# A change to a kernel

A Trainium2 kernel in raw Bass. Each change is traced through the code before it is run; then its result is given, and at the end why.

## The inputs

From the reference program:

~~~python
D_MODEL = 1024
BATCH = 1
SEQ = 512
DEPTH = 1
D_FF = 2816
POOL_WIDTH = D_MODEL // 2
POOL_WINDOWS = (2, 4, 8, 16)
N_POOL_GROUPS = len(POOL_WINDOWS)
POOL_GROUP = POOL_WIDTH // N_POOL_GROUPS
HEAD_DIM = 64
N_HEADS = D_MODEL // HEAD_DIM
N_KV_HEADS = N_HEADS // 8
GQA_GROUP = N_HEADS // N_KV_HEADS
WINDOW = 128
BLOCK = 128
ATTN_WIDTH = N_HEADS * HEAD_DIM
KV_WIDTH = N_KV_HEADS * HEAD_DIM
N_BRANCHES = 2
IN_WIDTH = POOL_WIDTH + ATTN_WIDTH + 2 * KV_WIDTH + N_BRANCHES * D_MODEL
RMS_EPS = 1e-6
kernel_name = "hybrid_pool_swa_sink_macaron_layer"
_drawn_inputs = setup_inputs
def setup_inputs(seed: int = 0) -> dict:
    key = jax.random.key(seed)
    ks = jax.random.split(key, 24)
    f32 = jnp.float32
    def nrm(k, shape, fan_in):
        return jax.random.normal(k, shape, f32) * (fan_in ** -0.5)
    def gain(k, shape):
        return jnp.ones(shape, f32) + 0.02 * jax.random.normal(k, shape, f32)
    return {
        "x": jax.random.normal(ks[0], (BATCH, SEQ, D_MODEL), f32),
        "ffn1_norm": gain(ks[1], (D_MODEL,)),
        "ffn1_w_gate": nrm(ks[2], (D_MODEL, D_FF), D_MODEL),
        "ffn1_w_up": nrm(ks[3], (D_MODEL, D_FF), D_MODEL),
        "ffn1_w_down": nrm(ks[4], (D_FF, D_MODEL), D_FF),
        "mix_norm": gain(ks[5], (D_MODEL,)),
        "w_in": nrm(ks[6], (D_MODEL, IN_WIDTH), D_MODEL),
        "pool_w": nrm(ks[7], (N_POOL_GROUPS, POOL_GROUP, POOL_GROUP), POOL_GROUP),
        "pool_scale": gain(ks[8], (POOL_WIDTH,)),
        "w_pool_out": nrm(ks[9], (POOL_WIDTH, D_MODEL), POOL_WIDTH),
        "q_norm": gain(ks[10], (HEAD_DIM,)),
        "k_norm": gain(ks[11], (HEAD_DIM,)),
        "sinks": 0.5 * jax.random.normal(ks[12], (N_HEADS,), f32),
        "w_attn_out": nrm(ks[13], (ATTN_WIDTH, D_MODEL), ATTN_WIDTH),
        "gate_bias": 0.01 * jax.random.normal(ks[14], (N_BRANCHES * D_MODEL,), f32),
        "w_out": nrm(ks[15], (D_MODEL, D_MODEL), D_MODEL),
        "ffn2_norm": gain(ks[16], (D_MODEL,)),
        "ffn2_w_gate": nrm(ks[17], (D_MODEL, D_FF), D_MODEL),
        "ffn2_w_up": nrm(ks[18], (D_MODEL, D_FF), D_MODEL),
        "ffn2_w_down": nrm(ks[19], (D_FF, D_MODEL), D_FF),
    }
def setup_inputs(seed=0):
    import zlib
    import numpy as np
    out = dict(_drawn_inputs(seed))
    spreads = {}
    factors = {'ffn1_norm': 6.111,
     'mix_norm': 5.659,
     'pool_scale': 20.523,
     'q_norm': 45.022,
     'k_norm': 45.226,
     'sinks': 200.0,
     'gate_bias': 33.041,
     'ffn2_norm': 24.849}
    for name, (base, spread) in spreads.items():
        noise = np.random.default_rng([zlib.crc32(name.encode()), seed]).standard_normal(out[name].shape)
        drawn = base * np.exp(spread * noise) if base else spread * noise
        out[name] = __import__('jax').numpy.asarray(drawn.astype(out[name].dtype))
    for name, factor in factors.items():
        out[name] = (out[name] * factor).astype(out[name].dtype)
    return out
~~~

## The kernel

This version passes the check below. Parts that the changes do not touch are left out, as marked.

~~~python
from contextlib import ExitStack
import numpy as np
import concourse.bass as bass
from concourse import mybir
F32 = mybir.dt.float32
F32R = mybir.dt.float32r
ALU = mybir.AluOpType
ACT = mybir.ActivationFunctionType
P = 128
TOK = 512
D = 1024
DT = D // P
FF = 2816
FT = FF // P
# ... lines 15 to 21 left out
NB = TOK // BLK
EPS = 1e-6
MASKED = -1e30
SLOTS = 4
TILES = 8
UNIT = TILES * P
HALF = DT // 2
# ... lines 29 to 35 stand in the diff
U_DN1 = U_GU1 + 2 * PLAIN[0]
# ... lines 37 to 43 left out
U_WO = U_AO + DT
U_GU2 = U_WO + DT
# ... lines 46 to 69 left out
M_RINV = M_BIAS + 64
# ... lines 71 to 73 left out
M_HIGH = M_RAW + SLOTS * UNIT * 4
M_STAGE = M_HIGH + SLOTS * UNIT * 4
M_MOVING = M_STAGE + 12288
M_HID = M_MOVING + 15 * 4096
# ... lines 78 to 90 stand in the diff
        def put(name, shape, at, dt=F32):
            return nc.alloc_sbuf_tensor_at(name, shape, dt, offset=at)
        def sem(name):
            return ctx.enter_context(nc.semaphore(name))
# ... lines 95 to 98 left out
        rinv = put("rinv", [P, TOK], M_RINV)
# ... lines 100 to 115 left out
        head_cols = consts[:, C_HEADS:C_HEADS + P:HD]
# ... lines 117 to 133 stand in the diff
        at_low = (M_MOVING, M_MOVING + 8192, M_STAGE + 6144)
        ds = [put(f"down_sums_{k}", [P, 2, 4, P], o) for k, o in enumerate(at_low)]
        ds_l = [put(f"down_sums_low_{k}", [P, 2, 4, P], o, F32R) for k, o in enumerate(at_low)]
# ... lines 137 to 139 left out
        def blocks(name, a, s31, s2, a22, s4, high_a, high_s31, high_s2, high_a22, high_s4):
            wide, one = [P, UNIT], [P, UNIT // 2]
            return dict(
                a=put(name + "_a1", wide, a), a_l=put(name + "_a1_low", wide, a, F32R),
                s31=[put(f"{name}_s31_{q}", wide, o) for q, o in enumerate(s31)],
                s31_l=[put(f"{name}_s31_low_{q}", wide, o, F32R) for q, o in enumerate(s31)],
# ... lines 146 to 148 left out
                s4_l=[put(f"{name}_s4_low_{q}", one, o, F32R) for q, o in enumerate(s4)],
# ... lines 150 to 157 left out
        gate_w = blocks("gate", m, (m + 4096, m + 8192), m + 12288, m + 14336, (m + 16384, m + 18432),
                        m + 20480, m + 24576, m + 28672, m + 30720, m + 32768)
# ... lines 160 to 215 left out
        psum = ctx.enter_context(nc.psum_tensor("psum", [P, 8, TOK], F32))
# ... lines 217 to 223 left out
        unit_used = sem("unit_used")
# ... lines 225 to 252 left out
        u_scaled = sem("u_blocks_scaled")
        ts_summed = sem("moving_sums_done")
        moving_high = sem("moving_blocks_high")
        moving_low = sem("moving_blocks_low")
# ... lines 257 to 262 stand in the diff
        pooled_ready = sem("pooled_ready")
# ... lines 264 to 305 left out
        pt_low = sem("pt_low_done")
# ... lines 307 to 310 left out
        attn_low = sem("attn_low_done")
# ... lines 312 to 320 left out
        gains = (params[:, P_N1:P_N1 + DT], params[:, P_MIX:P_MIX + DT], params[:, P_N2:P_N2 + DT])
# ... lines 322 to 334 left out
        def proj_bank(u):
# ... lines 336 to 341 stand in the diff
            return (g if g < PAIRS[0] else g - PAIRS[0]) % 2
# ... lines 343 to 346 left out
        def done(n, i, pos):
            return STEPS * (first_pair(n) + i) + pos + 1
# ... lines 349 to 370 left out
        def turned_lows(nb, j):
            return j if is_first(nb) else 12 * nb - 8 + 3 * j
# ... lines 373 to 388 left out
        def at(t, k, n=1):
            return t[:, bass.ds(k, n)]
        block = ctx.enter_context(nc.Block())
        @block.sync
        def _(sp):
# ... lines 394 to 417 left out
                             ).then_inc(w["a22_landed"], 16)
# ... lines 419 to 424 stand in the diff
                sp.wait_ge(unit_used, u + 1)
                load_a1(n, 0, 1, up_w)
                sp.wait_ge(unit_used, u + 2)
                load_s31(n, 0, 1, up_w)
                sp.wait_ge(unit_used, u + 3)
                load_a22(n, 0, 1, up_w)
                sp.wait_ge(unit_used, u + 4)
# ... lines 432 to 480 left out
            for u in range(SLOTS, U_DN1):
# ... lines 482 to 487 stand in the diff
            for u in range(U_DN1 + SLOTS, U_POOL + SLOTS):
                load_used(u)
            for u in range(U_POOL + SLOTS, U_GU2 + SLOTS):
# ... lines 491 to 498 stand in the diff
            for u in range(U_DN2 + SLOTS, UNITS):
# ... lines 500 to 508 left out
        def _(pe):
# ... lines 510 to 595 left out
            def multiply(bank, wh, wl, xh, xl, fresh):
                o = psum[:, bank, 0:HT]
                for c in range(HALF):
                    w = slice(c * P, (c + 1) * P)
                    pe.matmul(o, wh[:, w], xh[:, c, :], start=fresh and c == 0, stop=False, skip_group_check=not fresh)
                    pe.matmul(o, wh[:, w], xl[:, c, :], start=False, stop=False, skip_group_check=not fresh)
                    mm = pe.matmul(o, wl[:, w], xh[:, c, :], start=False, stop=c == HALF - 1,
                                   skip_group_check=not fresh)
                mm.then_inc(product, 1)
            def pair(n, i, F):
                g = first_pair(n) + i
                x = 4 * ((i + PAIRS[n]) % 2)
                first, one, two = slice(0, UNIT // 2), slice(0, UNIT // 2), slice(UNIT // 2, UNIT)
# ... lines 609 to 657 stand in the diff
                for k, w in enumerate((gate_w, up_w)):
                    s2(k, w)
                    s1(k, w)
                for k, w in enumerate((gate_w, up_w)):
# ... lines 662 to 851 left out
            def gate(nb, j, tiles=range(TILES)):
                project(U_GATE + SLOTS * nb + j, j, (1, 2, 3, 2)[j], uh, ul, tiles=tiles)
# ... lines 854 to 919 left out
        def _(act):
# ... lines 921 to 925 left out
            def next_unit(u0, i=0):
                refill(u0 + SLOTS + SLOTS * i, u0 % SLOTS, u0 // SLOTS + 2 + i)
            def scale_high(n, c):
# ... lines 929 to 932 left out
                act.activation(u_of[n][0][:, bass.ds(c, 1), :], h[:, bass.ds(c, 1), :], ACT.Identity,
                               scale=at(gains[n], c)).then_inc(u_high[n], 1)
# ... lines 935 to 939 left out
            def high_of_sum(n):
                if n < 2:
                    act.wait_ge(consts_landed, 16)
                    act.activation(every[:, :], ones, ACT.Copy).then_inc(ones_exact, 1)
                act.wait_ge(summed[n], DT + 1)
                act.activation(acc_high[:, :], acc[:, :], ACT.Copy).then_inc(acc_rounded, 1)
# ... lines 946 to 948 left out
# ... lines 949 to 961 stand in the diff
            def high_s2(g, w):
                act.wait_ge(w["summed"], 2 * g + 1)
                act.activation(w["s2_h"][:, :], w["s2"][:, :], ACT.Copy).then_inc(w["high"], 1)
            def high_s31(g, w):
                act.wait_ge(w["s31_summed"][buffer(g)], 16 * fills(g))
                act.activation(w["s31_h"][:, :], w["s31"][buffer(g)][:, :], ACT.Copy).then_inc(w["high"], 1)
# ... lines 968 to 973 left out
            def high_late(g, w):
                high_s4(g, w)
                high_a22(g, w)
            def copy_part(to, bank):
                act.activation(to, psum[:, bank, 0:HT], ACT.Copy).then_inc(part_copied, 1)
            def hidden_high(n, f, F):
                if f < PLAIN[n]:
                    act.wait_ge(F["hidden"], f + 1)
                else:
                    i, second = (f - PLAIN[n]) // 2, (f - PLAIN[n]) % 2
                    act.wait_ge(pair_hidden, 3 * (first_pair(n) + i) + (3 if second else 1))
# ... lines 985 to 1046 stand in the diff
            def pair(n, i, base, F):
# ... lines 1048 to 1050 left out
                left, right = slice(0, HT), slice(HT, TOK)
                act.wait_ge(product, done(n, i, 0))
# ... lines 1053 to 1087 left out
                if more:
                    high_a1(g + 1, up_w)
                    high_s2(g + 1, gate_w)
                    act.wait_ge(product, done(n, i, 8))
                    high_s31(g + 1, gate_w)
                else:
# ... lines 1094 to 1103 stand in the diff
                    high_s31(g + 1, up_w)
# ... lines 1105 to 1113 stand in the diff
                    pair(n, i, base, F)
            def hidden_sums_high(n, k):
                act.wait_ge(sums_done, sums_count(n, f"t{k}"))
                act.activation(hs_h[k][:, :, :], hs[k][:, :, :], ACT.Copy).then_inc(sums_high, 1)
# ... lines 1118 to 1206 left out
            for u in range(1, SLOTS):
# ... lines 1208 to 1213 stand in the diff
            ffn_up(0, U_GU1, ffn1)
# ... lines 1215 to 1217 left out
            def stage_qk(nb):
                if not (isinstance(nb, int) and nb == 0):
                    act.wait_ge(scored, 4 * nb)
                act.activation(qs_h[:, :, :], q[:, :, bass.ds(nb * BLK, BLK)], ACT.Identity,
                               scale=params[:, P_QN:P_QN + 1]).then_inc(q_block_high, 1)
# ... lines 1223 to 1318 left out
            def gate(nb, j):
                act.wait_ge(init_done, 1)
                act.wait_ge(gate_scaled, 4 * nb + j + 1)
                to = gt[:, j:j + 1, :] if j < 2 else th_attn[:, bass.ds(2 * nb + j - 2, 1), :]
                act.activation(to, gt[:, j % 2:j % 2 + 1, :], ACT.Tanh, scale=0.5,
                               bias=half_bias[:, bass.ds(4 * nb + j, 1)]).then_inc(gate_tanh, 1)
            def turned_part(nb, j):
                act.wait_ge(turned, 4 * nb + j + 1)
                act.activation(pt_h[:, halves(nb)[0], :], psum[:, window_bank(nb), :], ACT.Copy).then_inc(pt_high, 1)
# ... lines 1328 to 1339 left out
            def step(nb, j):
                before, second = behind(nb, j, 1), behind(nb, j, 2)
                staging = j == SLOTS - 1 and not (isinstance(nb, int) and nb == NB - 1)
                if second is not None:
                    small_part(*second)
# ... lines 1345 to 1363 stand in the diff
            with act.Fori(1, NB - 1) as nb:
# ... lines 1365 to 1367 left out
            for j in range(1, SLOTS):
# ... lines 1369 to 1376 stand in the diff
                m = SLOTS * i + j
                next_unit(U_AO + j, i)
                act.wait_ge(merged, m + 1)
                act.activation(mg_h[:, bass.ds(m, 1), :], gt[:, j % 2:j % 2 + 1, :], ACT.Copy).then_inc(merged_high, 1)
# ... lines 1381 to 1383 left out
            for half in range(2):
                for j in range(SLOTS):
                    c = HALF * half + j
# ... lines 1387 to 1392 stand in the diff
            hidden_down(1, U_GU2, ffn2)
# ... lines 1394 to 1396 left out
        def _(pool):
# ... lines 1398 to 1407 left out
                pool.tensor_tensor(w["s4_l"][g % 2][:, :], w["s4"][g % 2][:, :], w["s4_h"][:, :],
                                   ALU.subtract).then_inc(w["late"], 1)
            def low_a22(g, w):
                pool.wait_ge(w["high"], 5 * g + 5)
                pool.tensor_tensor(w["a22_l"][:, :], w["a22"][:, :], w["a22_h"][:, :],
                                   ALU.subtract).then_inc(w["late"], 1)
# ... lines 1414 to 1462 left out
            def step(nb, j):
                normalize(nb, j)
                following = behind(nb, j, -1)
                if following is not None:
# ... lines 1467 to 1474 left out
                    if j == SLOTS - 2 and isinstance(nb, int) and nb == NB - 1:
# ... lines 1476 to 1482 stand in the diff
            for s in range(SLOTS):
# ... lines 1484 to 1499 left out
        def _(dve):
# ... lines 1501 to 1518 left out
            def residual(n, c, bank, scale, done):
                dve.scalar_tensor_tensor(out=tile(h, c), in0=psum[:, bank, :], scalar=scale, in1=tile(h, c),
                                         op0=ALU.mult, op1=ALU.add).then_inc(done, 1)
            def residual_of(c):
                return dve.scalar_tensor_tensor(out=tile(h, c), in0=psum[:, c, :], scalar=0.5, in1=tile(h, c),
                                                op0=ALU.mult, op1=ALU.add)
            def newton(y, v, t):
# ... lines 1526 to 1543 stand in the diff
                dve.wait_ge(unit_used, base + 2 * f + 2)
                dve.tensor_tensor(up[:, k, :], psum[:, bank + 1, :], rinv[:, :], ALU.mult).then_inc(F["up_scaled"], 1)
# ... lines 1546 to 1576 stand in the diff
                s1 = w["s31"][buffer(g)][:, UNIT // 2:UNIT]
# ... lines 1578 to 1584 left out
                dve.tensor_tensor(w["a_l"][:, :], w["a"][:, :], w["a_h"][:, :], ALU.subtract).then_inc(w["low"], 1)
            def low_s2(g, w):
                dve.wait_ge(w["high"], 5 * g + 2)
                dve.tensor_tensor(w["s2_l"][:, :], w["s2"][:, :], w["s2_h"][:, :], ALU.subtract).then_inc(w["low"], 1)
            def low_s31(g, w):
                dve.wait_ge(w["high"], 5 * g + 3)
                dve.tensor_tensor(w["s31_l"][buffer(g)][:, :], w["s31"][buffer(g)][:, :], w["s31_h"][:, :],
                                  ALU.subtract).then_inc(w["low"], 1)
            def late_lows(g, w):
                dve.wait_ge(w["high"], 5 * g + 4)
                dve.tensor_tensor(w["s4_l"][g % 2][:, :], w["s4"][g % 2][:, :], w["s4_h"][:, :],
                                  ALU.subtract).then_inc(w["late"], 1)
                dve.wait_ge(w["high"], 5 * g + 5)
                dve.tensor_tensor(w["a22_l"][:, :], w["a22"][:, :], w["a22_h"][:, :],
                                  ALU.subtract).then_inc(w["late"], 1)
            def plain(n, base, F):
                g = first_pair(n)
                def plain_tile(f):
                    plain_scaled(n, base, f, F)
                    plain_hidden(f, F)
                def unit_low(u):
# ... lines 1606 to 1676 stand in the diff
                dve.wait_ge(F["hidden_high"], f + 1)
# ... lines 1678 to 1695 stand in the diff
                f = PLAIN[n] + 2 * i
                more = i + 1 < PAIRS[n]
                def add_part(to, bank, pos, copied):
                    dve.wait_ge(product, done(n, i, pos))
                    dve.wait_ge(part_copied, 6 * g + copied)
                    dve.tensor_tensor(to, psum[:, bank, left], to, ALU.add).then_inc(part_summed, 1)
# ... lines 1702 to 1714 left out
                if more:
                    low_s31(g + 1, gate_w)
                else:
                    hidden_low(0, F)
# ... lines 1719 to 1731 stand in the diff
                    pair(n, i, F)
# ... lines 1733 to 1899 left out
            second_half(1)
# ... lines 1901 to 1907 stand in the diff
            down_half(U_DN1 + DOWN, ffn1, 1, 1)
            norm_factor(1)
            dve.memset(xp[:, 0:PAD], 0.0)
            then(dve.memset(win[:, :, 0:PAD], 0.0))
            def scaled(u, to, done):
                dve.wait_ge(unit_used, u + 1)
# ... lines 1914 to 2017 left out
            def denominators(nb, j):
                b = j % 2
                dve.wait_ge(prob_written, written(nb, j) + (5 if is_first(nb) else 6))
                dve.tensor_tensor(den[:, b, :], rows[:, b, :], esink[:, b, :], ALU.add).then_inc(den_done, 1)
                dve.wait_ge(den_done, 4 * nb + j + 1)
                dve.reciprocal(rden[:, b, :], den[:, b, :]).then_inc(rden_done, 1)
            def gate(nb, j):
                dve.wait_ge(unit_used, U_GATE + SLOTS * nb + j + 1)
                dve.tensor_tensor(gt[:, j % 2, :], psum[:, (1, 2, 3, 2)[j], :], rinv[:, :], ALU.mult
                                  ).then_inc(gate_scaled, 1)
# ... lines 2028 to 2032 left out
            def turned_part(nb, j):
                dve.wait_ge(pt_high, 4 * nb + j + 1)
                k, bank = halves(nb)[0], window_bank(nb)
                dve.tensor_tensor(pt_l[:, k, :], psum[:, bank, :], pt_h[:, k, :], ALU.subtract).then_inc(pt_low, 1)
                if not is_first(nb):
                    up_to = upper[:, :].unsqueeze(1).to_broadcast([P, 4, BLK])
                    dve.tensor_tensor(four_heads(pt_h[:, 1, :]), four_heads(psum[:, bank, :]), up_to, ALU.mult
                                      ).then_inc(pt_low, 1)
                    dve.wait_ge(pt_low, turned_lows(nb, j) + 1)
                    dve.tensor_tensor(four_heads(pt_l[:, 1, :]), four_heads(pt_l[:, 0, :]), up_to, ALU.mult
                                      ).then_inc(pt_low, 1)
# ... lines 2044 to 2073 left out
            def step(nb, j):
                before, second = behind(nb, j, 1), behind(nb, j, 2)
# ... lines 2076 to 2082 left out
                turned_part(*before)
                if j == SLOTS - 1 and not (isinstance(nb, int) and nb in (0, NB - 1)):
                    stage(nb + 1)
                if j in (1, 2):
# ... lines 2087 to 2094 stand in the diff
            with dve.Fori(1, NB - 1) as nb:
                for j in range(1, SLOTS):
                    step(nb, j)
                step(nb + 1, 0)
# ... lines 2099 to 2106 stand in the diff
                o = gt[:, m % 2, :]
                dve.wait_ge(unit_used, U_AO + m + 1)
                if m >= 2:
                    dve.wait_ge(merged_low, m - 1)
                dve.scalar_tensor_tensor(out=o, in0=tile(th_attn, m), scalar=1.0, in1=psum[:, 4 + m % SLOTS, :],
                                         op0=ALU.add, op1=ALU.mult).then_inc(attn_gated, 1)
# ... lines 2113 to 2123 left out
            for c in range(DT):
                dve.wait_ge(unit_used, U_WO + c + 1)
# ... lines 2126 to 2132 stand in the diff
def _tiles(w):
    return w.reshape(w.shape[0] // P, P, w.shape[1] // P, P).transpose(0, 2, 1, 3)
# ... lines 2135 to 2142 left out
        for half in range(2):
# ... lines 2144 to 2159 left out
    for nb in range(NB):
# ... lines 2161 to 2174 left out
    before = np.where(i[None] > i[:, None], 0.0, MASKED)
# ... lines 2176 to 2206 left out
~~~

## The check

Each version is built for the chip and then run in the instruction-level simulator with its race detector on. The run must end, and the outputs must be finite and agree with the reference within bounds. A version can fail by a data race, a semaphore race, a deadlock, NaN or inf, wrong values, a read of memory that it has not written, or a refusal by the build. The simulator fills memory that was never written with NaN and refuses most reads of bytes that still belong to an earlier tile. The race detector takes semaphore waits and drains, with what follows from them, as order. Queue order serves between TensorE's matmuls and transposes, except in the row-tile case below; on another engine it does not order a compute instruction's write after an earlier compute instruction's read, whatever the distance. It also counts as data races, when nothing orders them, two engines on one PSUM bank and 32-partition quadrant, reads included; two matmuls from different row tiles of one tiling mode into one bank and quadrant; and two Pool instructions in which different Q7 cores both read or both write the same 16 partitions, the cores being counted from each operand's start partition. A wait on an engine's compute instruction covers its earlier compute instructions. Most reads of SBUF or PSUM bytes last written under another tensor's name are refused, padding included.

## Change 1, to the kernel above

~~~diff
--- before.py
+++ after.py
@@ -29,7 +29,7 @@
 TURN_AT = 3
 DOWN = FT * HALF // TILES
 HT = TOK // 2
-PLAIN = (8, 6)
+PLAIN = (6, 4)
 PAIRS = tuple((FT - p) // 2 for p in PLAIN)
 STEPS = 14
 U_GU1 = 0
@@ -78,13 +78,13 @@
 M_HID_H = M_MOVING + 3 * 4096
 M_LOW = M_STAGE + 6144
 M_MIX = M_LOW + SLOTS * UNIT * 4
-SUM_BANK = (1, 4, 3)
+SUM_BANK = (1, 4, 1)
 def plain_bank(n, f):
     k = PLAIN[n] - 1 - f
     return (0, 6, 2, 4)[k % 4] if PAIRS[n] % 2 else (4, 6, 2, 0)[k % 4]
 NEW1, NEW3, NEW2, NEW4 = range(4)
-B21, B22, B11, B12 = range(4)
-NT2, NT1, T3, T4 = range(4)
+B11, B12, B21, B22 = ((kh, half) for kh in range(2) for half in range(2))
+NT1, NT2, T3, T4 = range(4)
 def layer_kernel(nc, x_in, consts_in, params_in, poolw_in, weights_in, out):
     ctx = ExitStack()
     with ctx:
@@ -117,17 +117,16 @@
         hid = put("hidden", [P, FT, TOK], M_HID)
         hid_l = put("hidden_low", [P, FT, TOK], M_HID, F32R)
         hid_h = put("hidden_high", [P, FT, TOK], M_HID_H, F32R)
-        fu_h = put("ffn_u_high", [P, DT, TOK], M_HID + 6 * 2048, F32R)
-        fu_l = put("ffn_u_low", [P, DT, TOK], M_HID + 14 * 2048, F32R)
-        silu = put("silu", [P, 2, TOK], M_STAGE)
-        up = put("up", [P, 2, TOK], M_STAGE + 4096)
-        gate_t = put("gate", [P, 2, TOK], M_STAGE + 8192)
-        ub = put("u_blocks", [P, 4, HALF, HT], M_MOVING)
-        ub_l = put("u_blocks_low", [P, 4, HALF, HT], M_MOVING, F32R)
-        ts = put("moving_sums", [P, 4, HALF, HT], M_MOVING + 16384)
-        ts_l = put("moving_sums_low", [P, 4, HALF, HT], M_MOVING + 16384, F32R)
-        ub_h = put("u_blocks_high", [P, 3, HALF, HT], M_MOVING + 32768, F32R)
-        ts_h = put("moving_sums_high", [P, 4, HALF, HT], M_MOVING + 45056, F32R)
+        fu_h = put("ffn_u_high", [P, DT, TOK], M_HID - 32768, F32R)
+        fu_l = put("ffn_u_low", [P, DT, TOK], M_HID - 16384, F32R)
+        both = put("gate_and_up", [P, 2, 2, TOK], M_STAGE)
+        gate_t, up = both[:, 0, :, :], both[:, 1, :, :]
+        ub = put("u_unscaled", [P, DT, TOK], M_HID + (FT - DT) * 2048)
+        at_ts = [M_STAGE + 8192 + 4096 * k for k in (5, 4, 0, 2)]
+        at_ts_h = [M_STAGE + 8192 + 4096 * k for k in (7, 6, 1, 3)]
+        ts = [put(f"moving_sum_{t}", [P, HALF, HT], o) for t, o in enumerate(at_ts)]
+        ts_l = [put(f"moving_sum_low_{t}", [P, HALF, HT], o, F32R) for t, o in enumerate(at_ts)]
+        ts_h = [put(f"moving_sum_high_{t}", [P, HALF, HT], o, F32R) for t, o in enumerate(at_ts_h)]
         hs = [put(f"hidden_sums_{k}", [P, 4, HT], M_RINV + 8192 * k) for k in range(len(SETS))]
         hs_l = [put(f"hidden_sums_low_{k}", [P, 4, HT], M_RINV + 8192 * k, F32R) for k in range(len(SETS))]
         hs_h = [put(f"hidden_sums_high_{k}", [P, 4, HT], M_RINV + 8192 * k + 4096, F32R) for k in range(len(SETS))]
@@ -257,6 +256,7 @@
         product = sem("product_done")
         part_copied = sem("part_copied")
         part_summed = sem("part_summed")
+        pair_scaled = sem("pair_scaled")
         pair_silu = sem("pair_silu")
         pair_hidden = sem("pair_hidden")
         pool_scaled = sem("pool_scaled")
@@ -336,6 +336,8 @@
             return u - U_POOL if u < U_K else 4 + (u - U_POOL) % SLOTS
         def low_of(u):
             return low if U_POOL <= u < U_GU2 else raw_low
+        def block_of(t, b):
+            return t[:, HALF * b[0]:HALF * (b[0] + 1), HT * b[1]:HT * (b[1] + 1)]
         def first_pair(n):
             return PAIRS[0] if n else 0
         def buffer(g):
@@ -419,6 +421,7 @@
             def gate_prologue(n):
                 load_a1(n, 0, 0, gate_w)
                 load_s31(n, 0, 0, gate_w)
+            def gate_prologue_rest(n):
                 load_s31(n, 1, 0, gate_w)
                 load_a22(n, 0, 0, gate_w)
             def up_prologue(n, u):
@@ -482,6 +485,8 @@
                 load_used(u)
                 if u == SLOTS + 4:
                     gate_prologue(0)
+                if u == SLOTS + 5:
+                    gate_prologue_rest(0)
             up_prologue(0, U_DN1 - SLOTS)
             pairs(0)
             first_down(0, U_DN1)
@@ -491,8 +496,10 @@
                 load_low(u)
             for u in range(U_GU2 + SLOTS, U_DN2):
                 load_used(u)
-                if u == U_GU2 + SLOTS + 2:
+                if u == U_GU2 + SLOTS:
                     gate_prologue(1)
+                if u == U_GU2 + SLOTS + 1:
+                    gate_prologue_rest(1)
             up_prologue(1, U_DN2 - SLOTS)
             pairs(1)
             first_down(1, U_DN2)
@@ -609,49 +616,46 @@
                 s = g % 2
                 def moving(count):
                     if i == 0:
-                        pe.wait_ge(moving_low, 7 * n + count)
+                        pe.wait_ge(moving_low, 4 * n + count)
                 def a11(k, w):
                     pe.wait_ge(w["low"], 3 * g + 1)
                     if i >= 2:
-                        pe.wait_ge(pair_hidden if k else pair_silu, 3 * g - 3)
+                        pe.wait_ge(pair_scaled, 3 * g - 3)
                     else:
                         pe.wait_ge(F["up_scaled" if k else "gate_scaled"], PLAIN[n] - 3)
-                    moving(1)
-                    multiply(x + k, w["a_h"][:, one], w["a_l"][:, one], ub_h[:, B11], ub_l[:, B11], True)
+                    multiply(x + k, w["a_h"][:, one], w["a_l"][:, one], block_of(fu_h, B11), block_of(fu_l, B11), True)
                 def a12(k, w):
                     if i:
                         pe.wait_ge(part_summed, 6 * g - 5 + k)
                     else:
                         pe.wait_ge(F["up_scaled" if k else "gate_scaled"], PLAIN[n] - 2)
-                    moving(2)
-                    multiply(2 + k, w["a_h"][:, two], w["a_l"][:, two], ub_h[:, B21], ub_l[:, B21], True)
+                    multiply(2 + k, w["a_h"][:, two], w["a_l"][:, two], block_of(fu_h, B21), block_of(fu_l, B21), True)
                 def s2(k, w):
                     pe.wait_ge(w["low"], 3 * g + 2)
                     pe.wait_ge(part_copied, 6 * g + 1 + k)
-                    moving(3)
-                    multiply(x + k, w["s2_h"], w["s2_l"], ts_h[:, NT2], ts_l[:, NT2], False)
+                    moving(2)
+                    multiply(x + k, w["s2_h"], w["s2_l"], ts_h[NT2], ts_l[NT2], False)
                 def s1(k, w):
                     pe.wait_ge(w["low"], 3 * g + 3)
                     if i:
                         pe.wait_ge(part_summed, 6 * g - 2 + 2 * k)
                     else:
                         pe.wait_ge(F["up_scaled" if k else "gate_scaled"], PLAIN[n])
-                    moving(4)
-                    multiply(6 + k, w["s31_h"][:, two], w["s31_l"][buffer(g)][:, two], ts_h[:, NT1], ts_l[:, NT1], True)
+                    moving(2)
+                    multiply(6 + k, w["s31_h"][:, two], w["s31_l"][buffer(g)][:, two], ts_h[NT1], ts_l[NT1], True)
                 def s3(k, w):
                     pe.wait_ge(part_copied, 6 * g + 3 + 2 * k)
-                    moving(5)
-                    multiply(x + k, w["s31_h"][:, one], w["s31_l"][buffer(g)][:, one], ts_h[:, T3], ts_l[:, T3], False)
+                    moving(3)
+                    multiply(x + k, w["s31_h"][:, one], w["s31_l"][buffer(g)][:, one], ts_h[T3], ts_l[T3], False)
                 def s4(k, w):
                     pe.wait_ge(w["late"], 2 * g + 1)
                     pe.wait_ge(part_copied, 6 * g + 4 + 2 * k)
-                    moving(6)
-                    multiply(6 + k, w["s4_h"], w["s4_l"][s], ub_h[:, B22], ub_l[:, B22], False)
+                    multiply(6 + k, w["s4_h"], w["s4_l"][s], block_of(fu_h, B22), block_of(fu_l, B22), False)
                 def a22(k, w):
                     pe.wait_ge(w["late"], 2 * g + 2)
                     pe.wait_ge(part_summed, 6 * g + 3 + 2 * k)
-                    moving(7)
-                    multiply(x + k, w["a22_h"], w["a22_l"], ts_h[:, T4], ts_l[:, T4], False)
+                    moving(4)
+                    multiply(x + k, w["a22_h"], w["a22_l"], ts_h[T4], ts_l[T4], False)
                 for k, w in enumerate((gate_w, up_w)):
                     a11(k, w)
                     a12(k, w)
@@ -949,13 +953,13 @@
             def gate_silu_tile(f, F):
                 k = f % 2
                 act.wait_ge(F["gate_scaled"], f + 1)
-                act.activation(silu[:, k, :], gate_t[:, k, :], ACT.Silu).then_inc(F["gate_silu"], 1)
-            def block_high(n, b):
-                act.wait_ge(u_scaled, DT * (n + 1))
-                act.activation(ub_h[:, b], ub[:, b], ACT.Copy).then_inc(moving_high, 1)
-            def sum_high(n, t, count):
-                act.wait_ge(ts_summed, 4 * n + count)
-                act.activation(ts_h[:, t], ts[:, t], ACT.Copy).then_inc(moving_high, 1)
+                act.activation(gate_t[:, k, :], gate_t[:, k, :], ACT.Silu).then_inc(F["gate_silu"], 1)
+            def unscaled(n, c):
+                act.activation(ub[:, c:c + 1, :], h[:, c:c + 1, :], ACT.Identity, scale=at(gains[2 * n], c)
+                               ).then_inc(u_scaled, 1)
+            def sum_high(n, t):
+                act.wait_ge(ts_summed, 4 * n + t + 1)
+                act.activation(ts_h[t][:, :, :], ts[t][:, :, :], ACT.Copy).then_inc(moving_high, 1)
             def high_a1(g, w):
                 act.wait_ge(w["a_landed"], 16 * (g + 1))
                 act.activation(w["a_h"][:, :], w["a"][:, :], ACT.Copy).then_inc(w["high"], 1)
@@ -985,62 +989,45 @@
                 act.activation(hid_h[:, f, :], hid[:, f, :], ACT.Copy).then_inc(F["hidden_high"], 1)
             def plain(n, base, F):
                 g = first_pair(n)
-                sums = ((NT2, 2), (NT1, 2)), ((T3, 3), (T4, 4))
                 if n:
+                    sum_high(n, NT1)
+                    sum_high(n, NT2)
+                    sum_high(n, T3)
                     next_unit(base)
+                    gate_silu_tile(0, F)
                     next_unit(base + 1)
+                    sum_high(n, T4)
+                    high_a1(g, gate_w)
+                    gate_silu_tile(1, F)
+                    next_unit(base + 2)
+                    high_s2(g, gate_w)
+                    high_s31(g, gate_w)
+                    gate_silu_tile(2, F)
+                    next_unit(base + 3)
+                    high_late(g, gate_w)
+                else:
+                    next_unit(base + 1)
+                    for c in range(HALF, DT):
+                        unscaled(n, c)
+                    next_unit(base + 2)
+                    sum_high(n, NT1)
+                    next_unit(base + 3)
                     gate_silu_tile(0, F)
-                    next_unit(base + 2)
-                    block_high(n, B11)
-                    block_high(n, B21)
                     gate_silu_tile(1, F)
-                    block_high(n, B22)
-                    next_unit(base + 3)
-                    for t, count in sums[0]:
-                        sum_high(n, t, count)
+                    sum_high(n, NT2)
                     next_unit(base + 4)
-                    for t, count in sums[1]:
-                        sum_high(n, t, count)
-                    high_a1(g, gate_w)
+                    sum_high(n, T3)
+                    sum_high(n, T4)
                     gate_silu_tile(2, F)
                     next_unit(base + 5)
+                    gate_silu_tile(3, F)
+                    next_unit(base + 6)
+                    high_a1(g, gate_w)
                     high_s2(g, gate_w)
+                    next_unit(base + 7)
                     high_s31(g, gate_w)
-                    next_unit(base + 6)
-                    gate_silu_tile(3, F)
-                    next_unit(base + 7)
+                    gate_silu_tile(4, F)
                     high_late(g, gate_w)
-                    gate_silu_tile(4, F)
-                else:
-                    next_unit(base + 1)
-                    next_unit(base + 2)
-                    next_unit(base + 3)
-                    gate_silu_tile(0, F)
-                    next_unit(base + 4)
-                    block_high(n, B11)
-                    block_high(n, B21)
-                    next_unit(base + 5)
-                    gate_silu_tile(1, F)
-                    block_high(n, B22)
-                    next_unit(base + 6)
-                    next_unit(base + 7)
-                    gate_silu_tile(2, F)
-                    next_unit(base + 8)
-                    for t, count in sums[0]:
-                        sum_high(n, t, count)
-                    gate_silu_tile(3, F)
-                    for t, count in sums[1]:
-                        sum_high(n, t, count)
-                    next_unit(base + 9)
-                    gate_silu_tile(4, F)
-                    high_a1(g, gate_w)
-                    next_unit(base + 10)
-                    next_unit(base + 11)
-                    high_s2(g, gate_w)
-                    high_s31(g, gate_w)
-                    high_late(g, gate_w)
-                    gate_silu_tile(5, F)
-                    gate_silu_tile(6, F)
                 high_a1(g, up_w)
                 high_s2(g, up_w)
                 high_s31(g, up_w)
@@ -1094,10 +1081,10 @@
                     refill(base + 2 * PLAIN[n], 0, U_DN1 // SLOTS + 1 if not n else U_DN2 // SLOTS + 1, first=True)
                     for f in range(4):
                         hidden_high(n, f, F)
-                act.wait_ge(part_summed, 6 * g + 4)
-                if i:
-                    act.wait_ge(pair_hidden, 3 * g)
-                act.activation(silu[:, 0, :], gate_t[:, 0, :], ACT.Silu).then_inc(pair_silu, 1)
+                act.wait_ge(pair_scaled, 3 * g + 1)
+                act.activation(gate_t[:, 1, right], gate_t[:, 1, right], ACT.Silu, scale=-1.0).then_inc(pair_silu, 1)
+                act.wait_ge(pair_scaled, 3 * g + 2)
+                act.activation(gate_t[:, 0, :], gate_t[:, 0, :], ACT.Silu).then_inc(pair_silu, 1)
                 if more:
                     high_s2(g + 1, up_w)
                     act.wait_ge(product, done(n, i, 10))
@@ -1105,9 +1092,8 @@
                 else:
                     hidden_high(n, 4, F)
                     hidden_high(n, 5, F)
-                act.activation(silu[:, 1, right], gate_t[:, 1, right], ACT.Silu, scale=-1.0).then_inc(pair_silu, 1)
-                act.wait_ge(product, done(n, i, 12))
-                act.activation(silu[:, 1, left], psum[:, x, left], ACT.Silu, scale=-1.0).then_inc(pair_silu, 1)
+                act.wait_ge(pair_scaled, 3 * g + 3)
+                act.activation(gate_t[:, 1, left], gate_t[:, 1, left], ACT.Silu, scale=-1.0).then_inc(pair_silu, 1)
             def ffn_up(n, base, F):
                 plain(n, base, F)
                 for i in range(PAIRS[n]):
@@ -1208,6 +1194,8 @@
                 second_half(u)
             for c in range(DT):
                 square(0, c, c)
+            for c in range(HALF):
+                unscaled(0, c)
             high_of_sum(0)
             next_unit(U_GU1)
             root(0)
@@ -1345,19 +1333,18 @@
                 own_part(nb, j)
                 if staging:
                     stage_qk(nb + 1)
-                else:
+                gate(*before)
+                if not staging:
                     next_unit(U_GATE + before[1], before[0])
+                turned_part(*before)
                 if second is not None:
                     attn_part(*second)
-                turned_part(*before)
                 if staging:
                     next_unit(U_GATE + before[1], before[0])
                 exps(nb, j)
-                gate(nb, j)
                 if j == 0:
                     stage_v(nb)
             exps(0, 0)
-            gate(0, 0)
             for j in range(1, SLOTS):
                 step(0, j)
             step(1, 0)
@@ -1369,8 +1356,9 @@
                 step(NB - 1, j)
             small_part(NB - 1, SLOTS - 2)
             next_unit(U_GATE + SLOTS - 1, NB - 1)
+            gate(NB - 1, SLOTS - 1)
+            turned_part(NB - 1, SLOTS - 1)
             attn_part(NB - 1, SLOTS - 2)
-            turned_part(NB - 1, SLOTS - 1)
             small_part(NB - 1, SLOTS - 1)
             attn_part(NB - 1, SLOTS - 1)
             def merge_part(i, j):
@@ -1387,6 +1375,7 @@
                     next_unit(U_WO + c)
                     scale_high(2, c)
                     square(2, c, c)
+                    unscaled(1, c)
             high_of_sum(2)
             root(2)
             ffn_up(1, U_GU2, ffn2)
@@ -1476,7 +1465,7 @@
                         pool.wait_ge(pt_low, turned_lows(nb, j) + 3)
                         low_part(U_GATE + SLOTS + SLOTS * nb + j, j)
                 else:
-                    pool.wait_ge(attn_low, 4 * NB)
+                    pool.wait_ge(pt_low, turned_lows(nb, j) + 3)
                     low_part(U_GATE + SLOTS + SLOTS * nb + j, j)
             stage_k(0)
             stage_v(0)
@@ -1526,18 +1515,26 @@
                 then(dve.tensor_tensor(t, y, y, ALU.mult))
                 then(dve.tensor_tensor(t, t, v, ALU.mult))
                 then(dve.tensor_scalar(t, t, -0.5, 1.5, ALU.mult, ALU.add))
-            def norm_factor(n):
+            def norm_split(n):
                 dve.wait_ge(acc_rounded, n + 1)
                 dve.tensor_tensor(acc_low[:, :], acc[:, :], acc_high[:, :], ALU.subtract).then_inc(acc_split, 1)
+            def norm_variance(n):
                 dve.wait_ge(ss_ready, n + 1)
                 dve.tensor_scalar(sq[:, 0, :], psum[:, SUM_BANK[n], :], 1.0 / D, EPS, ALU.mult, ALU.add
                                   ).then_inc(var_ready, 1)
+            def norm_root(n):
                 dve.wait_ge(root_ready, n + 1)
                 then(dve.reciprocal(rinv[:, :], sq[:, 1, :]))
                 newton(rinv[:, :], sq[:, 0, :], acc[:, :])
                 then(dve.tensor_tensor(rinv[:, :], rinv[:, :], acc[:, :], ALU.mult))
+            def norm_factor(n):
+                norm_split(n)
+                norm_variance(n)
+                norm_root(n)
             def plain_scaled(n, base, f, F):
                 k, bank = f % 2, plain_bank(n, f)
+                if f >= 2:
+                    dve.wait_ge(F["hidden"], f - 1)
                 dve.wait_ge(unit_used, base + 2 * f + 1)
                 dve.tensor_tensor(gate_t[:, k, :], psum[:, bank, :], rinv[:, :], ALU.mult
                                   ).then_inc(F["gate_scaled"], 1)
@@ -1546,31 +1543,28 @@
             def plain_hidden(f, F):
                 dve.wait_ge(F["gate_silu"], f + 1)
                 dve.wait_ge(F["up_scaled"], f + 1)
-                dve.tensor_tensor(hid[:, f, :], up[:, f % 2, :], silu[:, f % 2, :], ALU.mult
+                dve.tensor_tensor(hid[:, f, :], up[:, f % 2, :], gate_t[:, f % 2, :], ALU.mult
                                   ).then_inc(F["hidden"], 1)
-            def scale_blocks(n):
-                for c in range(DT):
-                    kh, kt = c // HALF, c % HALF
-                    dve.scalar_tensor_tensor(
-                        out=ub[:, 2 - 2 * kh:4 - 2 * kh, kt, :], in0=h[:, c, :].rearrange("p (a t) -> p a t", a=2),
-                        scalar=at(gains[2 * n], c), in1=rinv[:, :].rearrange("p (a t) -> p a t", a=2),
-                        op0=ALU.mult, op1=ALU.mult).then_inc(u_scaled, 1)
-            def sum_blocks(n):
-                dve.wait_ge(u_scaled, DT * (n + 1))
-                dve.tensor_tensor(ts[:, NT1], ub[:, B11], ub[:, B12], ALU.subtract).then_inc(ts_summed, 1)
-                dve.wait_ge(ts_summed, 4 * n + 1)
-                dve.scalar_tensor_tensor(out=ts[:, NT2], in0=ts[:, NT1], scalar=-1.0, in1=ub[:, B22],
-                                         op0=ALU.mult, op1=ALU.subtract).then_inc(ts_summed, 1)
-                dve.tensor_tensor(ts[:, T3], ub[:, B22], ub[:, B12], ALU.subtract).then_inc(ts_summed, 1)
-                dve.wait_ge(ts_summed, 4 * n + 2)
-                dve.scalar_tensor_tensor(out=ts[:, T4], in0=ts[:, NT2], scalar=-1.0, in1=ub[:, B21],
-                                         op0=ALU.mult, op1=ALU.subtract).then_inc(ts_summed, 1)
-            def block_low(n, b, count):
-                dve.wait_ge(moving_high, 7 * n + count)
-                dve.tensor_tensor(ub_l[:, b], ub[:, b], ub_h[:, b], ALU.subtract).then_inc(moving_low, 1)
-            def sum_low(n, t, count):
-                dve.wait_ge(moving_high, 7 * n + count)
-                dve.tensor_tensor(ts_l[:, t], ts[:, t], ts_h[:, t], ALU.subtract).then_inc(moving_low, 1)
+            def sum_moving(n, t):
+                b11, b12, b21, b22 = (block_of(ub, b) for b in (B11, B12, B21, B22))
+                dve.wait_ge(u_scaled, DT * n + (HALF if t == NT1 else DT))
+                if t == NT1:
+                    ins = dve.tensor_tensor(ts[t][:, :, :], b11, b12, ALU.subtract)
+                if t == NT2:
+                    dve.wait_ge(ts_summed, 4 * n + NT1 + 1)
+                    ins = dve.scalar_tensor_tensor(out=ts[t][:, :, :], in0=ts[NT1][:, :, :], scalar=-1.0, in1=b22,
+                                                   op0=ALU.mult, op1=ALU.subtract)
+                if t == T3:
+                    ins = dve.tensor_tensor(ts[t][:, :, :], b22, b12, ALU.subtract)
+                if t == T4:
+                    dve.wait_ge(ts_summed, 4 * n + NT2 + 1)
+                    ins = dve.scalar_tensor_tensor(out=ts[t][:, :, :], in0=ts[NT2][:, :, :], scalar=-1.0, in1=b21,
+                                                   op0=ALU.mult, op1=ALU.subtract)
+                ins.then_inc(ts_summed, 1)
+            def sum_low(n, t):
+                dve.wait_ge(moving_high, 4 * n + t + 1)
+                dve.tensor_tensor(ts_l[t][:, :, :], ts[t][:, :, :], ts_h[t][:, :, :], ALU.subtract
+                                  ).then_inc(moving_low, 1)
             def weight_sums(g, w):
                 dve.wait_ge(w["a_landed"], 16 * (g + 1))
                 dve.wait_ge(w["s31_summed"][buffer(g)], 16 * fills(g))
@@ -1606,71 +1600,57 @@
                     dve.wait_ge(high_done, u + 1)
                     dve.tensor_tensor(raw_low[:, u % SLOTS, :], raw[:, u % SLOTS, :], high[:, u % SLOTS, :],
                                       ALU.subtract).then_inc(plain_low, 1)
-                plain_scaled(n, base, 0, F)
                 if n:
+                    plain_scaled(n, base, 0, F)
                     unit_low(base + 4)
-                scale_blocks(n)
-                unit_low(base + 5 if n else base + 7)
-                plain_hidden(0, F)
-                plain_tile(1)
-                if n:
-                    unit_low(base + 6)
-                else:
-                    unit_low(base + 8)
-                    unit_low(base + 9)
-                sum_blocks(n)
-                if n:
-                    block_low(n, B11, 1)
-                    block_low(n, B21, 2)
-                    unit_low(base + 7)
-                    plain_tile(2)
-                    sum_low(n, NT2, 4)
-                    sum_low(n, NT1, 5)
-                    unit_low(base + 8)
+                    sum_moving(n, T4)
+                    sum_low(n, NT1)
+                    sum_low(n, NT2)
+                    plain_hidden(0, F)
+                    unit_low(base + 5)
+                    plain_tile(1)
                     weight_sums(g, gate_w)
                     low_a1(g, gate_w)
+                    unit_low(base + 6)
+                    sum_low(n, T3)
+                    sum_low(n, T4)
+                    low_s2(g, gate_w)
+                    unit_low(base + 7)
+                    low_s31(g, gate_w)
+                    plain_tile(2)
+                else:
+                    plain_scaled(n, base, 0, F)
+                    unit_low(base + 7)
+                    plain_scaled(n, base, 1, F)
+                    sum_moving(n, NT2)
+                    plain_hidden(0, F)
+                    plain_hidden(1, F)
+                    sum_moving(n, T3)
+                    sum_moving(n, T4)
+                    unit_low(base + 8)
+                    plain_scaled(n, base, 2, F)
+                    sum_low(n, NT1)
+                    sum_low(n, NT2)
+                    plain_hidden(2, F)
                     unit_low(base + 9)
-                    plain_tile(3)
-                    low_s2(g, gate_w)
-                    low_s31(g, gate_w)
+                    plain_scaled(n, base, 3, F)
+                    sum_low(n, T3)
+                    sum_low(n, T4)
+                    plain_hidden(3, F)
                     unit_low(base + 10)
-                    unit_low(base + 11)
-                    sum_low(n, T3, 6)
-                    block_low(n, B22, 3)
-                    sum_low(n, T4, 7)
-                    plain_tile(4)
-                else:
-                    plain_tile(2)
-                    unit_low(base + 10)
-                    block_low(n, B11, 1)
-                    block_low(n, B21, 2)
-                    plain_tile(3)
-                    unit_low(base + 11)
-                    sum_low(n, NT2, 4)
-                    sum_low(n, NT1, 5)
-                    unit_low(base + 12)
-                    plain_tile(4)
                     weight_sums(g, gate_w)
                     low_a1(g, gate_w)
-                    unit_low(base + 13)
-                    sum_low(n, T3, 6)
-                    block_low(n, B22, 3)
-                    unit_low(base + 14)
-                    sum_low(n, T4, 7)
-                    plain_tile(5)
-                    unit_low(base + 15)
                     low_s2(g, gate_w)
+                    unit_low(base + 11)
+                    plain_scaled(n, base, 4, F)
                     low_s31(g, gate_w)
-                    plain_scaled(n, base, 6, F)
+                    plain_hidden(4, F)
                 late_lows(g, gate_w)
                 dve.wait_ge(unit_used, base + 2 * PLAIN[n] - 1)
                 weight_sums(g, up_w)
                 low_a1(g, up_w)
                 low_s2(g, up_w)
                 low_s31(g, up_w)
-                if not n:
-                    dve.wait_ge(unit_used, base + 2 * PLAIN[n])
-                    plain_hidden(6, F)
                 plain_tile(PLAIN[n] - 1)
                 late_lows(g, up_w)
             def hidden_low(f, F):
@@ -1678,18 +1658,21 @@
                 dve.tensor_tensor(hid_l[:, f, :], hid[:, f, :], hid_h[:, f, :], ALU.subtract
                                   ).then_inc(F["hidden_low"], 1)
             left, right = slice(0, HT), slice(HT, TOK)
+            def two_of(t):
+                return t.unsqueeze(1).to_broadcast([P, 2, t.shape[-1]])
             def second_tile(n, i):
                 g = first_pair(n) + i
                 x = 4 * ((i + PAIRS[n]) % 2)
                 f = PLAIN[n] + 2 * i + 1
-                dve.wait_ge(pair_silu, 3 * g + 2)
-                dve.wait_ge(part_summed, 6 * g + 5)
+                dve.wait_ge(product, done(n, i, 13))
+                dve.tensor_tensor(both[:, :, 1, left], psum[:, x:x + 2, left], two_of(rinv[:, left]), ALU.mult
+                                  ).then_inc(pair_scaled, 1)
+                dve.wait_ge(pair_silu, 3 * g + 1)
                 dve.scalar_tensor_tensor(out=hid[:, f, right], in0=up[:, 1, right], scalar=-1.0,
-                                         in1=silu[:, 1, right], op0=ALU.mult, op1=ALU.mult).then_inc(pair_hidden, 1)
+                                         in1=gate_t[:, 1, right], op0=ALU.mult, op1=ALU.mult).then_inc(pair_hidden, 1)
                 dve.wait_ge(pair_silu, 3 * g + 3)
-                dve.wait_ge(product, done(n, i, 13))
-                dve.scalar_tensor_tensor(out=hid[:, f, left], in0=psum[:, x + 1, left], scalar=-1.0,
-                                         in1=silu[:, 1, left], op0=ALU.mult, op1=ALU.mult).then_inc(pair_hidden, 1)
+                dve.scalar_tensor_tensor(out=hid[:, f, left], in0=up[:, 1, left], scalar=-1.0,
+                                         in1=gate_t[:, 1, left], op0=ALU.mult, op1=ALU.mult).then_inc(pair_hidden, 1)
             def pair(n, i, F):
                 g = first_pair(n) + i
                 x = 4 * ((i + PAIRS[n]) % 2)
@@ -1719,13 +1702,18 @@
                     hidden_low(1, F)
                 add_part(gate_t[:, 0, right], 6, 9, 3)
                 add_part(up[:, 1, right], x + 1, 10, 6)
+                dve.wait_ge(part_summed, 6 * g + 5)
+                dve.tensor_tensor(both[:, :, 1, right], both[:, :, 1, right], two_of(rinv[:, right]), ALU.mult
+                                  ).then_inc(pair_scaled, 1)
                 add_part(up[:, 0, right], 7, 11, 5)
+                dve.wait_ge(part_summed, 6 * g + 6)
+                dve.tensor_tensor(both[:, :, 0, :], both[:, :, 0, :], two_of(rinv[:, :]), ALU.mult
+                                  ).then_inc(pair_scaled, 1)
                 if more:
                     low_s2(g + 1, up_w)
                     low_s31(g + 1, up_w)
-                dve.wait_ge(pair_silu, 3 * g + 1)
-                dve.wait_ge(part_summed, 6 * g + 6)
-                dve.tensor_tensor(hid[:, f, :], silu[:, 0, :], up[:, 0, :], ALU.mult).then_inc(pair_hidden, 1)
+                dve.wait_ge(pair_silu, 3 * g + 2)
+                dve.tensor_tensor(hid[:, f, :], gate_t[:, 0, :], up[:, 0, :], ALU.mult).then_inc(pair_hidden, 1)
             def ffn_up(n, base, F):
                 plain(n, base, F)
                 for i in range(PAIRS[n]):
@@ -1901,7 +1889,10 @@
             dve.wait_ge(spun, 1)
             for c in range(DT):
                 add_square(0, c, c)
-            norm_factor(0)
+            norm_split(0)
+            norm_variance(0)
+            sum_moving(0, NT1)
+            norm_root(0)
             ffn_up(0, U_GU1, ffn1)
             clear_sum(1)
             down_half(U_DN1, ffn1, 0, 1)
@@ -2087,8 +2078,8 @@
                     pool_gate(nb, j - 1)
                 if second is not None:
                     attn_part(*second)
+                denominators(nb, j)
                 gate(nb, j)
-                denominators(nb, j)
             for j in range(1, SLOTS):
                 step(0, j)
             step(1, 0)
@@ -2099,8 +2090,8 @@
             for j in range(1, SLOTS):
                 step(NB - 1, j)
             attn_add(NB - 1, SLOTS - 2)
+            turned_part(NB - 1, SLOTS - 1)
             attn_part(NB - 1, SLOTS - 2)
-            turned_part(NB - 1, SLOTS - 1)
             attn_add(NB - 1, SLOTS - 1)
             attn_part(NB - 1, SLOTS - 1)
             def merge(m):
@@ -2126,7 +2117,13 @@
                 residual(2, c, c % SLOTS, 0.5, h_ready[2])
                 scale_low(2, c)
                 add_square(2, c, c)
-            norm_factor(2)
+                if c == 5:
+                    sum_moving(1, NT1)
+            norm_split(2)
+            sum_moving(1, NT2)
+            norm_variance(2)
+            sum_moving(1, T3)
+            norm_root(2)
             ffn_up(1, U_GU2, ffn2)
             down_half(U_DN2, ffn2, 0, 0)
             down_half(U_DN2 + DOWN, ffn2, 1, 0)
~~~

### Trace

1. The hunks in order.
 - Constants: `PLAIN` (6, 4), so `PAIRS` = (8, 9). `SUM_BANK[2]` goes from 3 to 1. Block names and order change.
 - Buffers: `silu` is gone and `gate_t`/`up` become views of `both`. `fu_h`/`fu_l` move to M_HID-32768 and M_HID-16384. `ub` moves to M_HID+28672. `ts`/`ts_h` are 4 KiB pieces.
 - Semaphore `pair_scaled` and helper `block_of` are added.
 - SP: the gate prologue is split and moved.
 - PE: moving operands and waits change.
 - ACT: `unscaled`, `sum_high`, `plain`, the pair's Silu, startup, and mix order.
 - Pool: the last `low_part` wait.
 - DVE: norm pieces, `sum_moving`, `sum_low`, `plain`, pair scaling, `second_tile`, mix order.

2. Does the unit count stay in phase with four slots? U_DN1 moves from 16 to 12, and the second FFN's plain units drop from 12 to 8. Both shifts are multiples of 4, so residues hold. SP tests u == 8 and 9 inside range(4, 12), and +4 and +5 inside +4..+7, so both prologues are issued.

3. PSUM banks. n=0: k = 5-f gives banks 6,4,0,2,6,4; the first pair has x=0. a11 needs f=2 read, and waits scaled 3 = 6-3. a12 needs f=3, and waits 4. s1 on bank 6 needs f=4, and waits 6. Pair 1 (x=4) needs f=5, already covered by that 6. n=1: banks 4,2,6,0 and x=4; the waits are 1, 2, 4 and cover f=0, 1, 2, then f=3 for pair 1. The norm sum in bank 1 meets tile f=3 only, because f=1 now takes banks 2 and 3. Bank use closes.

4. PE reuse of x at i>=2. The old waits named silu and hidden; now `3 * g - 3` on `pair_scaled` is the third increment of pair g-2, the DVE read of `psum[:, x:x + 2, left]`. ACT no longer reads that bank there. Closed.

5. Bytes. M_MOVING = M_STAGE+12288. `both` fills M_STAGE..+8192. ts = M_MOVING+16384, +12288, -4096, +4096. ts_h = +24576, +20480, +0, +8192. fu_h is +28672..45056 and fu_l is +45056..61440, ending at M_HID. None of these overlap one another. `ub` covers hidden tiles 14..21, first written in pair 4 of n=0, long after the sums.

6. Does `hid_h` (from M_MOVING+12288) destroy live operands? Tiles 0..5 reach +24576, covering ts NT1/NT2 and ts_h NT2. ACT writes them in the last pair after its copies. Copies 5 and 6 can only follow s2(1) and s1(1), the final readers of NT1/NT2. Tile 8 starts at fu_h; ACT gets there after `act.wait_ge(pair_scaled, 3 * g + 3)`, which follows product 13, the last. Closed for the order printed.

7. Second FFN, low slots: ts T3 at M_STAGE+8192 lies inside `low` slots still read by W_out matmuls. `sum_moving(1, T3)` stands after `norm_variance(2)`, whose `ss_ready` is PE work behind those matmuls. T4 comes later still. NT1 at c == 5 and fu_h in the W_out loop land in the mixing area, whose layout is left out; open.

8. Counts. ts_summed order is NT1, NT2, T3, T4 = 4n+1..4n+4, and `sum_high` waits 4n+t+1. moving_high has the same order. PE waits 2, 3, 4 match the `sum_low` order. u_scaled is 4 then 8 for n=0, 12 then 16 for n=1. `unscaled(1, c)` follows `scale_high(2, c)` and its h wait. At c == 5 DVE needs only ACT's c=3, so there is no cycle.

9. In-place lows: `sum_low(NT1)` overwrites what NT2 read; T4's wait on ts_summed 4n+2 lies between. T4 itself reads ts[NT2], and in n=1 `sum_low(NT2)` overwrites it with only moving_high 6 awaited, which does not cover T4. By the stated rule this is an unordered read then write on DVE. The overwriting instruction also reads exactly those bytes as its own input. The old n=1 code had the same shape: T4 reads B21, then `block_low(n, B21, 2)` overwrites it in place. No covering wait stands there either, yet that version is given as passing. This shows how the detector treated that shape but gives no order of its own, so some risk stays.

10. Plain schedule, n=0. DVE unit_low(7) needs ACT's next_unit(+3), which needs only PE unit 3 and ts_summed 1. plain_scaled(1), then NT2 after u_scaled 8; ACT silu 0 and 1 follow. unit_low(8) needs next_unit(+4), issued after sum_high NT2. Lows 9, 10, 11 pair with next_unit 5, 6, 7, and high_s2 gets its sums from weight_sums. n=1 pairs lows 4..7 with next_unit 0..3. No cycle. The staging rewrite at f>=2 gains `dve.wait_ge(F["hidden"], f - 1)`, which covers the DVE read of gate_t, now the silu holder.

11. Pair scaling. pair_scaled 3g+1 (right of tile 1) follows part_summed 6g+5, 3g+2 (tile 0) follows 6g+6, and 3g+3 follows product 13. ACT waits each before its in-place Silu, and the hidden products wait silu 3g+2, 3g+1, 3g+3. The new write of `both[:, :, 1, left]` follows the previous pair's read: product 13 hangs on part_summed 6g+5, a later DVE increment if second_tile(i-1) precedes that add. The PSUM input spans two banks of one tensor and the other input is SBUF, so one PSUM operand; legal.

12. ACT copies of the next pair into gate_t: DVE now reads gate_t last. The waits guarding those copies are left out. The placement of second_tile, on which ACT's end-of-pair wait depends, is also left out. Neither can be decided.

13. Values: gains times h unscaled goes into both the plain and block products. rinv is applied per token column after the sums, which is linear. The negated second tile keeps scale=-1.0 in Silu and in the product. The NT2, T3, T4 formulas are unchanged. Values agree.

14. Mix. ACT's gate(before) precedes turned_part(before). DVE's next write of gt[j%2] follows its wait on pt_high of j-1, which covers tanh of j-2. pool_gate(j-1) finds its tanh within the same step. Pool's last wait is 12*3-8+9+3 = 40, the full total 4+36 of pt_low. Reachable.

15. Weighing: every printed count, bank and byte range closes. The riskiest new access is `sum_low(NT2)` over T4's operand, with gate_t reuse across pairs next. For the first, no wait orders T4, so only its in-place form speaks for it; the line nearest to closing the staging reuse is `dve.wait_ge(F["hidden"], f - 1)`. The forecast is a pass, with a data race as the main alternative.

Verdict before the run: it passes the check (chance of passing: 69 in 100).

### Result

The version deadlocked.

~~~text
DeadlockException: Deadlock detected!
simulate(): machine quiescent with 43 timeline(s) still parked — deadlock:
  core 0 I-11734: parked on SemWait { wait: SyncWait { sync_type: semaphore, id: 128, ant_name: Some("high_done"), wait_mode: sem_ge_imm, wait_value: Some(92), wait_reg: None }, receive_overhead_ns: 7 }
  core 0 I-495: parked on SemWait { wait: SyncWait { sync_type: semaphore, id: 133, ant_name: Some("unit_used"), wait_mode: sem_ge_imm, wait_value: Some(92), wait_reg: None }, receive_overhead_ns: 0 }
  core 0 I-5108: parked on SemWait { wait: SyncWait { sync_type: semaphore, id: 130, ant_name: Some("plain_low"), wait_mode: sem_ge_imm, wait_value: Some(21), wait_reg: None }, receive_overhead_ns: 29 }
[cut]
~~~

## Trying a fix

The message parks one instruction on `high_done` 92. `unit_low(u)` waits for `u + 1`, so unit 91, likely `base + 7` of the second FFN; the bases are left out. The waits on `plain_low` 21 and `unit_used` 92 are likely later consumers; the ACT line is likely in the cut part. In `plain` with n=1, DVE calls `unit_low(base + 7)` before `plain_tile(2)`, which alone supplies `gate_scaled` 3. ACT calls `gate_silu_tile(2, F)`, which waits for that count, before `next_unit(base + 3)`, which rounds unit `base + 7`. Each waits for the other. Change 1's ACT order set it off. ACT must refill first. Moving `plain_tile(2)` up also serves, but alters more DVE order. In n=0 each refill precedes the Silu whose scaling follows its `unit_low`.

~~~diff
--- before.py
+++ after.py
@@ -1003,6 +1003,6 @@
                     high_s2(g, gate_w)
                     high_s31(g, gate_w)
+                    next_unit(base + 3)
                     gate_silu_tile(2, F)
-                    next_unit(base + 3)
                     high_late(g, gate_w)
                 else:
~~~

DVE passed `plain_tile(1)`, whose scaling waits for `unit_used` at `base + 4`, so the refill's likely slot wait is met. DVE can then take `unit_low(base + 7)`, `low_s31` and `plain_tile(2)`, and ACT's Silu follows. No count or byte range moves. What remains is unseen, the second FFN's pairs among it. A pass is more likely than not. Chance of passing: 77 in 100.

The patched version passed the check.

The run confirms that the exchange lets the whole check finish, the second FFN's pairs included; the patched version was not run on a chip. The bases, the slot wait, that `next_unit` raises `high_done`, and the roles of the other two parked waits were guesses at left-out lines. The patch cures the cycle, adds no wait and gives up only ScalarE's printed order of one refill and one Silu. Moving `plain_tile(2)` ahead of `unit_low(base + 7)` is another place to mend.

## Why change 1 failed

The rule that decides the case comes from the code: each engine's waits block everything issued after them. The Trainium skill's PSUM page says the ScalarE and VectorE queues are strict FIFO, so a chip would hang as well (not run). Before the change, VectorE also took `unit_low(base + 7)` ahead of `plain_tile(2)`, but ScalarE's n=1 list had `next_unit(base + 3)` and `next_unit(base + 4)` before `gate_silu_tile(2, F)`.

The trace in hindsight. The forecast was wrong. Step 10 went wrong: "n=1 pairs lows 4..7 with next_unit 0..3. No cycle." It matched counts without placing the silus between them. Listing both queues shows the fault. ScalarE has +0, silu 0, +1, silu 1, +2, silu 2, +3. VectorE has scaled 0, low 4, low 5, tile 1, low 6, low 7, tile 2. Silus 0 and 1 have their tiles ahead of the low that needs the following refill; silu 2 does not. The n=0 branch, traced in more detail, does close: scaled 3 precedes `unit_low(base + 10)`, and `next_unit(base + 7)` precedes silu 4.

Step 9's doubt about `sum_low(n, NT2)` after `sum_moving(n, T4)` concerns lines that the patched version also has, and the check reports nothing there. Step 15 named a data race as the main alternative and so ranked the wrong danger.

To carry over. When the issue list of an in-order engine is rewritten, merge it for each branch with the lists of the engines that it exchanges waits with, and check that every wait's producer stands ahead of anything that depends on that wait, since matching the counts alone does not exclude a cycle.
